# A change to a kernel

A Trainium2 kernel in raw Bass. Each change is traced through the code before it is run; then its result is given, and at the end why.

## The inputs

From the reference program:

~~~python
D_MODEL = 1024
BATCH = 1
SEQ = 256
DEPTH = 2
N_MIXERS = 2
N_A_LAYERS = (DEPTH + N_MIXERS - 1) // N_MIXERS
N_B_LAYERS = DEPTH // N_MIXERS
ATTN_HEAD_DIM = 128
ATTN_HEADS = D_MODEL // ATTN_HEAD_DIM
MOBA_BLOCK = 256
MOBA_TOPK = 3
Q_CHUNK = 128
ROPE_THETA = 10000.0
SSM_EXPAND = 2
SSM_D_INNER = SSM_EXPAND * D_MODEL
SSM_HEAD_DIM = 64
SSM_HEADS = SSM_D_INNER // SSM_HEAD_DIM
SSM_GROUPS = 8
SSM_HEADS_PER_GROUP = SSM_HEADS // SSM_GROUPS
SSM_STATE = 128
SSM_CONV = 4
SSM_CHUNK = 128
SSM_CONV_DIM = SSM_D_INNER + 2 * SSM_GROUPS * SSM_STATE
SSM_IN_DIM = SSM_D_INNER + SSM_CONV_DIM + SSM_HEADS
D_FF = 2816
EPS = 1e-6
DEPTH_2 = 1
HG_HEADS = 8
HG_DK = 128
HG_DV = D_MODEL // HG_HEADS
HG_CHUNK = 64
RET_HEADS = 8
RET_DV = D_MODEL // RET_HEADS
RET_DK = RET_DV // 2
RET_CHUNK = 128
ROPE_BASE = 10000.0
HG_Q = HG_HEADS * HG_DK
HG_V = HG_HEADS * HG_DV
RET_Q = RET_HEADS * RET_DK
RET_V = RET_HEADS * RET_DV
D_IN = sum(SPLITS)
_drawn_inputs = setup_inputs
def setup_inputs(seed=0):
    out = dict(first_inputs(seed))
    for name, value in second_inputs(seed + 1).items():
        if name != "x":
            out[name + "_2"] = value
    return out
def setup_inputs(seed=0):
    import zlib
    import numpy as np
    out = dict(_drawn_inputs(seed))
    spreads = {}
    factors = {'attn_q_norm': 4.641,
     'attn_k_norm': 5.414,
     'ssm_conv_b': 3.041,
     'norm_g_2': 6.492,
     'b_ada_2': 6.115,
     'hg_lb_logits_2': 8.0,
     'hg_norm_g_2': 8.0,
     'ret_norm_g_2': 8.0}
    for name, (base, spread) in spreads.items():
        noise = np.random.default_rng([zlib.crc32(name.encode()), seed]).standard_normal(out[name].shape)
        drawn = base * np.exp(spread * noise) if base else spread * noise
        out[name] = __import__('jax').numpy.asarray(drawn.astype(out[name].dtype))
    for name, factor in factors.items():
        out[name] = (out[name] * factor).astype(out[name].dtype)
    return out
~~~

## The kernel

This version passes the check below. Parts that the changes do not touch are left out, as marked.

~~~python
from contextlib import ExitStack
import numpy as np
import concourse.bass as bass
from concourse import mybir
F32 = mybir.dt.float32
R32 = mybir.dt.float32r
I32 = mybir.dt.int32
U32 = mybir.dt.uint32
ALU = mybir.AluOpType
ACT = mybir.ActivationFunctionType
X_AXIS = mybir.AxisListType.X
P = 128
SEQ = 256
TT = SEQ // P
# ... lines 15 to 19 left out
EPS = 1e-6
HEADS = 8
HD = 128
SCALE = HD ** -0.5
HALF = HD // 2
MASKED = -1e30
DI = 2048
GROUPS = 8
SH = 32
HPG = SH // GROUPS
SP = DI // SH
NB = GROUPS * 128
CONVD = DI + 2 * NB
TAPS = 4
GW = DI // GROUPS
KI = DI // P
HG_C = 64
LEVELS = 6
RH = 8
RDK = 64
RHALF = RDK // 2
SLOTS = 3
BUSY_BEFORE_X, BUSY_AFTER_X = 10, 4
BUSY_BEFORE_XN = 14
UNIT = 4 * 512
PARTS = 2
TWO_PI_HI = 6.28125
TWO_PI_MID = float(np.round((2 * np.pi - TWO_PI_HI) * 2 ** 20) / 2 ** 20)
TWO_PI_LO = float(2 * np.pi - TWO_PI_HI - TWO_PI_MID)
ROUND = 1.5 * 2.0 ** 23
def first_constants():
    i = np.arange(P)
    ident = np.eye(P)
    causal = np.where(i[None, :] <= i[:, None], 0.0, MASKED)
    runsum = (i[:, None] <= i[None, :]) * 1.0
    freq = np.broadcast_to(10000.0 ** (-np.arange(HALF) / HALF), (P, HALF))
    head = i[:, None]
    group_of_head = (head // HPG == np.arange(GROUPS)) * 1.0
    head_in_group = (head % HPG == np.arange(HPG)) * 1.0
    return np.concatenate([ident, causal, causal.T, runsum, np.ones((P, P)), freq, group_of_head, head_in_group],
                          1).astype(np.float32)
FIRST = {"ident": (0, P), "causal": (P, P), "causal_t": (2 * P, P), "runsum": (3 * P, P), "ones": (4 * P, P),
         "freq": (5 * P, HALF), "group_of_head": (5 * P + HALF, GROUPS), "head_in_group": (5 * P + HALF + GROUPS, HPG)}
FIRST_W = 5 * P + HALF + GROUPS + HPG
# ... lines 64 to 73 stand in the diff
    decay = np.concatenate([np.where(rel >= 0, np.exp(g * np.maximum(rel, 0)), 0.0) * RDK ** -0.5 for g in gamma], 1)
    xi = np.concatenate([np.exp(gamma[2 * j + (i[:, None] >= RDK)] * (t + 1.0)) for j in range(RH // 2)], 1)
    zeta = np.exp(gamma[None, :] * (P - 1.0 - i[:, None])) * RDK ** -0.5
    inv = 1.0 / (10000.0 ** np.linspace(0.0, 1.0, RHALF))
    ang = np.arange(SEQ)[:, None] * inv.astype(np.float32).astype(np.float64)[None, :]
    cos = np.cos(ang).reshape(TT, P, RHALF).transpose(1, 0, 2).reshape(P, TT * RHALF)
    sin = np.sin(ang).reshape(TT, P, RHALF).transpose(1, 0, 2).reshape(P, TT * RHALF)
# ... lines 81 to 87 stand in the diff
SECOND_W = _at
ROWS, _at = {}, 0
for _name, _n in (("ffn1_norm", 16), ("mix_norm", 16), ("ffn2_norm", 16), ("norm_g_2", 8), ("ssm_norm", 16),
                  ("ssm_conv_b", 32), ("c_2", 8), ("hg_lb_logits_2", 16)):
    ROWS[_name] = (_at, _n)
    _at += _n
assert _at == P
STAGES = [("ffn1_0", 3 * NFC), ("qkv", 12), ("wo", 4), ("ffn2_0", 3 * NFC), ("ffn1_1", 3 * NFC), ("ssm_xbc", 10),
          ("ssm_dt", 1), ("ssm_xbc_last", 6), ("ssm_z", 8), ("ssm_out", 8), ("ffn2_1", 3 * NFC), ("in2", 36),
          ("out2", 4)]
FFNS = ("ffn1_0", "ffn2_0", "ffn1_1", "ffn2_1")
FIRST_UNIT, UNITS = {}, 0
for _name, _n in STAGES:
    FIRST_UNIT[_name] = UNITS
    UNITS += _n
def place(unit, step=0, per=0):
    return unit + per * step, unit % SLOTS, unit // SLOTS + per // SLOTS * step
def build(nc, w, out):
    with ExitStack() as ctx:
        sems = {}
        def sem(name):
            if name not in sems:
                sems[name] = ctx.enter_context(nc.semaphore(name))
            return sems[name]
        counts = {}
        def in_order(engine, name):
            def order(*instructions):
                for i in instructions:
                    i.then_inc(sem(name), 1)
                counts[name] = counts.get(name, 0) + len(instructions)
                engine.wait_ge(sem(name), counts[name])
            return order
        top = [-(-nc.sbuf_base // 64) * 64]
        def at(offset, name, shape, dt=F32):
            t = nc.alloc_sbuf_tensor_at(name, shape, dt, offset=offset)
            size = int(np.prod(shape[1:])) * 4
            assert offset + size <= nc.sbuf_usable_end, (name, offset + size - nc.sbuf_usable_end)
            return t, offset + -(-size // 64) * 64
        def keep(name, shape, dt=F32):
            t, top[0] = at(top[0], name, shape, dt)
            return t
        def region(start):
            end = [start]
            def take(name, shape, dt=F32):
                t, end[0] = at(end[0], name, shape, dt)
# ... lines 133 to 143 left out
        last_hidT_hi, _ = at(ffn_tiles, "last_hidT_hi", [P, 2, SEQ], R32)
        last_hidT_lo, _ = at(ffn_tiles + 4 * TT * FC, "last_hidT_lo", [P, 2, SEQ], R32)
# ... lines 146 to 159 left out
        WORK = top[0]
        psum = ctx.enter_context(nc.psum_tensor("psum", [P, 8, 512], F32))
# ... lines 162 to 179 left out
        r, r_end = region(WORK)
        oT_hi = (r("oT_hi", [P, 4, SEQ], R32), hT_hi[:, 4:8, :])
        oT_lo = (r("oT_lo", [P, 4, SEQ], R32), hT_lo[:, 4:8, :])
        r, r_end = region(WORK + 8192)
# ... lines 184 to 193 left out
        qk_ss = r("qk_ss", [P, TT, 2 * HEADS])
        qk_ms = r("qk_ms", [P, TT, 2 * HEADS])
        qk_rstd = r("qk_rstd", [P, TT, 2 * HEADS])
# ... lines 197 to 201 left out
        top_s = r("top_s", [P, HEADS, TT])
        bias_s = r("bias_s", [P, HEADS, TT])
        sum_s = r("sum_s", [P, HEADS, TT])
        inv_s = r("inv_s", [P, HEADS, TT])
        assert max(r_end[0], start_end[0]) <= late_start
        r, r_end = region(WORK)
        conv = r("conv", [P, 2, 4, SEQ])
        r, r_end = region(WORK)
        cum_late = r("cum_late", [P, 2 * HPG, SEQ])
        z = r("z", [P, TT, DI])
        y = r("y", [P, TT, DI])
        r2, r2_end = region(r_end[0])
        xs = r("xs", [P, TT, DI])
        bcT = r("bcT", [P, 2 * GROUPS, SEQ])
        b_rows = r("b_rows", [P, GROUPS, P])
        yT_hi = r2("yT_hi", [P, KI, SEQ], R32)
        yT_lo = r2("yT_lo", [P, KI, SEQ], R32)
        r2, r2_end = region(r_end[0])
        xT = r("xT", [P, 2, 4, SEQ])
        xdt = r2("xdt", [P, 2, HPG, SP])
        x_decayed = r2("x_decayed", [P, HPG, SP])
        x_skip = r2("x_skip", [P, 2, HPG, SP])
        states = r2("states", [P, 2, GW])
        head_rows = r2("head_rows", [P, SEQ])
        per_head = {n: r(n, [P, SH]) for n in ("dt_bias", "a_rate", "d_skip", "end_decay", "start_decay")}
        per_token = {n: r(n, [P, TT, SH]) for n in ("dt_raw", "dt_exp", "dt_a", "dt_b", "dt_s", "dt_p", "dt", "a_dt",
                                                    "a_sum")}
        cum_early = r("cum_early", [P, 2 * HPG, SEQ])
        cum_dram = nc.dram_tensor("cum_rows", [SH, SEQ], F32, kind="Internal")
        y_ss = r("y_ss", [P, TT, GROUPS])
        y_ms = r("y_ms", [P, TT, GROUPS])
        y_rstd = r("y_rstd", [P, TT, GROUPS])
        assert r2_end[0] <= r_end[0]
        second = {}
        r, r_end = region(WORK)
        for zone in ("exp", "pair", "query", "key", "sum", "value", "ret_qk", "ret_v", "out_gate"):
            second[zone] = r_end[0]
            r_end[0] += 8192
        second["att"] = ffn_tiles
        def zoned(zone, name, shape, dt=F32, offset=0):
            return at(second[zone] + offset, name, shape, dt)[0]
        ada_in = zoned("pair", "ada_in", [P, 2, 3 * D])
        ada_term = zoned("sum", "ada_term", [P, 3 * D])
        ada = zoned("sum", "ada", [P, 3 * D], offset=12 * D)
        b_ada = zoned("ret_v", "b_ada", [1, 3 * D])
        h_tmp = zoned("pair", "h_tmp", [P, KD, SEQ])
        hg_exp = zoned("exp", "hg_exp", [P, HEADS, SEQ])
        hg_pair = zoned("pair", "hg_pair", [P, HEADS, SEQ])
        hg_q = zoned("query", "hg_q", [P, HEADS, SEQ])
# ... lines 251 to 257 stand in the diff
        out_a = zoned("key", "out_a", [P, TT, D])
        square_a = zoned("exp", "square_a", [P, TT, D])
        ret_qk = zoned("ret_qk", "ret_qk", [P, TT, 2, D // 2])
        ret_v = zoned("ret_v", "ret_v", [P, TT, D])
        ret_T = zoned("pair", "ret_T", [P, RH // 2, 2, SEQ])
        ret_q_cross = zoned("att", "ret_q_cross", [P, RH // 2, P])
        ret_k_end = zoned("att", "ret_k_end", [P, RH, RDK], offset=2048)
        ret_state = zoned("att", "ret_state", [P, RH // 2, P], offset=4096)
        ret_att = zoned("sum", "ret_att", [P, RH * TT, P])
        out_b = zoned("exp", "out_b", [P, TT, D])
        square_b = zoned("sum", "square_b", [P, TT, D])
        gate_a = zoned("out_gate", "gate_a", [P, TT, D])
        gate_b = zoned("query", "gate_b", [P, TT, D])
        mT_hi = zoned("pair", "mT_hi", [P, KD, SEQ], R32)
        mT_lo = zoned("value", "mT_lo", [P, KD, SEQ], R32)
        scaled = zoned("key", "scaled", [P, TT, D])
        const2_at = r_end[0]
        const2 = r("const2", [P, SECOND_W])
        rot = at(const2_at, "rot", [P, 3, RH, RHALF])[0]
        gain_row = r("gain_row", [P, D])
        sig = r("sig", [P, TT, 512])
        lb = r("lb", [P, HEADS])
        lb_rest = r("lb_rest", [P, HEADS])
        lb_top = r("lb_top", [P, HEADS])
        lb_e = r("lb_e", [P, 2, HEADS])
        hg_last = r("hg_last", [P, HEADS, SEQ // HG_C])
        head_ss = r("head_ss", [P, 2, TT * HEADS])
        head_ms = r("head_ms", [P, 2, TT * HEADS])
        head_rstd = r("head_rstd", [P, 2, TT * HEADS])
        def c2(name):
            a, n = SECOND[name]
            return const2[:, a:a + n]
        def halves_of(name, k0, n0, width=512):
            src = w[name][0].rearrange("(k p) n -> p k n", p=P)
            return [(k, src[:, k0 + k:k0 + k + 2, n0:n0 + width]) for k in (0, 2)]
        def load_unit(sp, unit, halves, step=0, per=0):
            n, slot, turn = place(unit, step, per)
            if unit >= SLOTS:
                sp.wait_ge(sem("lo_ready"), n - (SLOTS - 1))
            for dst, src in halves:
                sp.dma_start(dst, src).then_inc(sem(f"landed_{slot}"), 16)
        def split_hi(act, unit, step=0, per=0):
            if unit >= UNITS:
                return
            n, slot, turn = place(unit, step, per)
            act.wait_ge(sem(f"landed_{slot}"), 16 * PARTS * (turn + 1))
            if unit >= SLOTS:
                act.wait_ge(sem("unit_used"), n - (SLOTS - 1))
            act.activation(w_hi[:, slot, :], raw[:, slot, :], ACT.Copy).then_inc(sem("hi_ready"), 1)
        def split_lo(dve, unit, step=0, per=0):
            if unit >= UNITS:
                return
            n, slot, _ = place(unit, step, per)
            dve.wait_ge(sem("hi_ready"), n + 1)
            dve.tensor_tensor(w_lo[:, slot, :], raw[:, slot, :], w_hi[:, slot, :].bitcast(F32), ALU.subtract)\
               .then_inc(sem("lo_ready"), 1)
        def raw_unit(slot):
            return raw[:, slot, :].rearrange("p (k n) -> p k n", k=4)
        def load_linear(sp, stage, name, n0, k0s, chunks):
            u = FIRST_UNIT[stage]
            for c in range(chunks):
                for k0 in k0s:
                    slot = u % SLOTS
                    load_unit(sp, u, [(raw_unit(slot)[:, k:k + 2, :], src)
                                      for k, src in halves_of(name, k0, n0 + 512 * c)])
                    u += 1
# ... lines 324 to 347 left out
        def turned_chunk(pe, unit, banks, ready=None, between=None):
            for j in range(2):
                hi, lo = use_unit(pe, unit + j)
                for kk in range(4):
# ... lines 352 to 354 left out
                    for c in range(4):
                        to = psum[:, banks[c // 2], (c % 2) * SEQ:(c % 2 + 1) * SEQ]
                        a, b = hi[:, kk, c * P:(c + 1) * P], lo[:, kk, c * P:(c + 1) * P]
                        pe.matmul(to, a, hT_hi[:, k, :], start=k == 0 and c % 2 == 0, stop=False, skip_group_check=True)
                        pe.matmul(to, a, hT_lo[:, k, :], start=False, stop=False, skip_group_check=True)
                        m = pe.matmul(to, b, hT_hi[:, k, :], start=False, stop=k == KD - 1, skip_group_check=True)
# ... lines 361 to 434 left out
        def ffn_sp(sp, f, names, layer):
# ... lines 436 to 453 left out
            def down_rows(u, c, step=0, per=0):
                dst = raw[:, u % SLOTS, :].rearrange("p (k n) -> p k n", k=2)
                rows = down[:, bass.ds(c, 1), :, :].rearrange("p c k n -> p (c k) n")
                load_unit(sp, u, [(dst[:, k:k + 1, :], rows[:, k:k + 1, :]) for k in range(2)], step, per)
# ... lines 458 to 649 left out
        def angles_pool(pool):
# ... lines 651 to 655 left out
            order(pool.tensor_scalar(turns[:, 0, :, :], angle[:, 0, :, :], 1 / (2 * np.pi), 0.0, ALU.mult, ALU.add),
                  pool.tensor_scalar(turns[:, 1, :, :], angle[:, 1, :, :], 1 / (2 * np.pi), 0.25, ALU.mult, ALU.add))
# ... lines 658 to 662 left out
            order(pool.tensor_scalar(angle[:, 1, :, :], angle[:, 1, :, :], np.pi / 2, 0.0, ALU.add, ALU.add))
# ... lines 664 to 760 left out
        def rope_tables_dve(dve):
            dve.wait_ge(sem("trig"), 1)
            sin, cos = trig[:, 0, :, :], trig[:, 1, :, :]
            for g, name in enumerate(("q", "k")):
                for part, half, table, sign, h in (("cos", 0, cos, 1.0, 0), ("cos", 1, cos, 1.0, 1),
                                                   ("sin", 0, sin, -1.0, 1), ("sin", 1, sin, 1.0, 0)):
                    gain = gains[:, g:g + 1, h * HALF:(h + 1) * HALF].broadcast_to([P, TT, HALF])
                    dve.scalar_tensor_tensor(rope_c[name, part][:, :, half, :], table, sign, gain, ALU.mult, ALU.mult)\
# ... lines 769 to 795 left out
        HEAD_SLOTS = HEADS + 3
        def head_in(slot, step):
            h = slot - step
            return h if 0 <= h < HEADS else None
# ... lines 800 to 811 left out
        def attn_pe(pe):
# ... lines 813 to 823 left out
            def wo_tile(j, k):
# ... lines 825 to 827 left out
                for t in range(TT):
# ... lines 829 to 832 left out
                    m = pe.matmul(to, b, hi[:, k % 4, :], start=False, stop=k == HEADS - 1)
# ... lines 834 to 953 left out
        def by_head(table):
            return table.unsqueeze(2).broadcast_to([P, TT, 4, table.shape[2]])
# ... lines 956 to 988 left out
        def rope_dve(dve, c):
# ... lines 990 to 999 left out
            else:
                order(dve.tensor_tensor(rope_a[:, :, :, :], rope_a[:, :, :, :], rope_b[:, :, :, :], ALU.add))
                dve.wait_ge(sem("qk_rstd"), c + 1)
                r_ = qk_rstd[:, :, 4 * c:4 * c + 4].unsqueeze(3).broadcast_to([P, TT, 4, HD])
                dve.tensor_tensor(both, rope_a[:, :, :, :], r_, ALU.mult).then_inc(sem("roped"), 1)
        def bias_dve(dve, slot):
            order = in_order(dve, "vector_order")
            h = head_in(slot, 1)
            if h is not None:
                dve.wait_ge(sem("scores"), h + 1)
                diagonal = psum[:, 5, 0:3 * P].rearrange("p (b k) -> p b k", k=P)[:, 0:3:2, :]
                order(dve.tensor_tensor(diagonal, diagonal, c1("causal").unsqueeze(1).broadcast_to([P, 2, P]), ALU.add))
# ... lines 1012 to 1065 left out
        def ssm_pe(pe):
# ... lines 1067 to 1119 left out
            def scores(i):
# ... lines 1121 to 1123 left out
                else:
                    pe.wait_ge(sem("rows"), X_CHUNKS + B_CHUNKS)
                    pe.wait_ge(sem("xbc"), 4 * CHUNKS)
                ts = slice(t * P, (t + 1) * P)
                pe.matmul(psum[:, 4 + i % 2, 0:P], bcT[:, g, ts], bcT[:, GROUPS + g, ts], start=True, stop=True)\
# ... lines 1129 to 1135 left out
            def outputs(i):
# ... lines 1137 to 1142 left out
                bank = psum[:, 6 + i % 2, :]
                for hh in range(HPG):
                    m = pe.matmul(bank[:, hh * SP:(hh + 1) * SP], cum(i)[:, hh, :], xdt[:, i % 2, hh, :],
                                  start=True, stop=True)
                if t:
                    m = pe.matmul(bank[:, GW:2 * GW], bcT[:, GROUPS + g, P:SEQ], states[:, g % 2, :],
                                  start=True, stop=True)
                m.then_inc(sem("ssm_out"), 1)
            def turn_y(q):
# ... lines 1152 to 1156 left out
                for kk in range(4):
                    k, b = 4 * q + kk, 2 + 2 * (q % 2) + kk // 2
                    for t in range(TT):
                        at_ = (kk % 2) * SEQ + t * P
                        m = pe.transpose(psum[:, b, at_:at_ + P], y[:, t, k * P:(k + 1) * P], ident)
# ... lines 1162 to 1186 left out
        def ssm_turn(pe, c):
            pe.wait_ge(sem("xbc"), 4 * (c + 1))
            if c:
                pe.wait_ge(sem("rows"), c)
# ... lines 1191 to 1197 left out
        def ssm_act(act):
            norm_act(act, 4, ("mix_norm", KD), False, FIRST_UNIT["ssm_xbc"] - 1 + SLOTS)
            def copy_rows(c):
                act.wait_ge(sem("rows_ready"), c + 1)
                if c < X_CHUNKS:
                    act.activation(xs[:, :, 512 * c:512 * (c + 1)], psum[:, 4:6, :], ACT.Copy).then_inc(sem("rows"), 1)
                else:
                    g = 4 * (c - X_CHUNKS)
                    act.activation(b_rows[:, g:g + 4, :], psum[:, 4, :].rearrange("p (g n) -> p g n", g=4), ACT.Copy)\
                       .then_inc(sem("rows"), 1)
            for c in range(CHUNKS):
                if c == DT_CHUNK:
                    act.wait_ge(sem("unit_used"), FIRST_UNIT["ssm_dt"] + 1)
                    act.wait_ge(sem("rows"), X_CHUNKS)
# ... lines 1212 to 1250 left out
            def exps(i):
                act.wait_ge(sem("ssm_diff"), HPG * (i + 1))
                act.activation(cum(i), cum(i), ACT.Exp).then_inc(sem("decay"), 1)
# ... lines 1254 to 1312 left out
        def ssm_pool(pool):
# ... lines 1314 to 1325 left out
            pool.wait_ge(sem("rows"), X_CHUNKS)
# ... lines 1327 to 1356 left out
        def by_channel(ap):
            return ap.unsqueeze(2).broadcast_to([P, HPG, SP])
        def ssm_dve(dve):
# ... lines 1360 to 1362 left out
            across = lambda ap: ap.unsqueeze(1).broadcast_to([P, TT, SH])
            for c in range(CHUNKS):
# ... lines 1365 to 1401 left out
                for j in range(2):
                    dve.wait_ge(sem("conv_first"), 4 * c + 2 * j + 2)
                    for back in range(1, TAPS):
                        steps = []
                        for i in (2 * j, 2 * j + 1):
# ... lines 1407 to 1409 left out
                            steps.append(dve.scalar_tensor_tensor(to, src, taps[:, tap:tap + 1], to, ALU.mult, ALU.add))
# ... lines 1411 to 1416 left out
            def differences(i):
                g, t = divmod(i, TT)
                dve.wait_ge(sem(f"cum_in_{g // 2 % 2}"), 16 * (g // 4 + 1))
                for hh in range(HPG):
                    h = HPG * g + hh
                    dve.scalar_tensor_tensor(cum(i)[:, hh, :], cum(i)[:, hh, :],
                                             per_token["a_sum"][:, t, h:h + 1], c1("causal_t"),
                                             ALU.subtract, ALU.add).then_inc(sem("ssm_diff"), 1)
            def weigh(i):
                dve.wait_ge(sem("decay"), i + 1)
                dve.wait_ge(sem("ssm_scores"), i + 1)
                dve.tensor_tensor(cum(i), cum(i), psum[:, 4 + i % 2, 0:P].unsqueeze(1).broadcast_to([P, HPG, P]),
# ... lines 1429 to 1436 left out
            def finish(i):
# ... lines 1438 to 1442 left out
                bank = psum[:, 6 + i % 2, :]
                inside = bank[:, 0:GW].rearrange("p (h d) -> p h d", d=SP)
# ... lines 1445 to 1447 left out
                else:
                    y_order(dve.tensor_tensor(to, bank[:, GW:2 * GW].rearrange("p (h d) -> p h d", d=SP),
# ... lines 1450 to 1484 left out
        STEPS = 2 * (LEVELS + 1)
        K_ROWS, STATES_12, STATE_3, OUT_A, RET_TURN, RET_SCORES, RET_STATE, OUT_B = range(STEPS + 3, STEPS + 11)
# ... lines 1487 to 1498 left out
        def second_pe(pe):
# ... lines 1500 to 1507 left out
            for i in range(TICKS):
                c, j = NT + i // 2, i % 2
                if j == 0:
                    pe.wait_ge(sem("in2_out"), c - 1)
                hi, lo = use_unit(pe, u + 2 * NT + i)
                for kk in range(4):
                    k = 4 * j + kk
                    for t in range(TT):
                        to = psum[:, pair_banks(c)[t], :]
                        a, b = hT_hi[:, k, t * P:(t + 1) * P], hT_lo[:, k, t * P:(t + 1) * P]
                        pe.matmul(to, a, hi[:, kk, :], start=k == 0, stop=False)
                        pe.matmul(to, a, lo[:, kk, :], start=False, stop=False)
                        m = pe.matmul(to, b, hi[:, kk, :], start=False, stop=k == KD - 1)
                m.then_inc(sem("unit_used"), 1)
                second_pe_tick(pe, i)
            def turn_m(half):
                pe.wait_ge(sem("m"), half + 1)
                for k in range(4 * half, 4 * half + 4):
                    for t in range(TT):
                        a = (k % 2) * SEQ + t * P
                        m = pe.transpose(psum[:, 4 + k // 2, a:a + P], out_a[:, t, k * P:(k + 1) * P], ident)
                    m.then_inc(sem("m_turned"), 1)
            u = FIRST_UNIT["out2"]
            for n in range(2):
                turn_m(n)
                pe.wait_ge(sem("in2_out"), len(CHUNKS2) - 1 + n)
                linear_unit(pe, u + n, 0, KD, mT_hi, mT_lo, pair_banks(n), ("mT", 0))
            linear_unit(pe, u + 2, 4, KD, mT_hi, mT_lo, pair_banks(0), ("mT", 0))
            hi, lo = use_unit(pe, u + 3)
            for t in range(TT):
                to = psum[:, pair_banks(1)[t], :]
                for kk in range(4):
                    a, b = mT_hi[:, 4 + kk, t * P:(t + 1) * P], mT_lo[:, 4 + kk, t * P:(t + 1) * P]
                    pe.matmul(to, a, hi[:, kk, :], start=False, stop=False)
                    pe.matmul(to, a, lo[:, kk, :], start=False, stop=False)
                    m = pe.matmul(to, b, hi[:, kk, :], start=False, stop=kk == 3)
                m.then_inc(sem("unit_used" if t else "out_part"), 1)
        def second_pe_tick(pe, i):
            s = i - 1
            if 0 <= s < STEPS:
                level, half = divmod(s, 2)
                if level:
                    pe.wait_ge(sem("hg_pair"), 2 * (s - 1))
                else:
# ... lines 1552 to 1565 stand in the diff
                pe.wait_ge(sem("hg_att"), STEPS)
                for n in range(HEADS * TT):
                    h, t = divmod(n, TT)
                    m = pe.transpose(psum[:, 4 + n // 4, n % 4 * P:(n % 4 + 1) * P],
                                     hg_k[:, h, t * P:(t + 1) * P], ident)
# ... lines 1571 to 1601 stand in the diff
                for j in range(RH // 2):
                    for a in range(2):
                        for t in range(TT):
                            at_ = a * SEQ + t * P
                            m = pe.transpose(psum[:, 4 + j, at_:at_ + P], ret_qk[:, t, a, j * P:(j + 1) * P], ident)
                    m.then_inc(sem("ret_turned"), 1)
            if i == RET_SCORES:
                pe.wait_ge(sem("ret_T"), 4)
                for n in range(RH * TT):
                    j, odd, t = n // 4, n // 2 % 2, n % 2
                    rows, ts = slice(odd * RDK, (odd + 1) * RDK), slice(t * P, (t + 1) * P)
                    at_ = j % 2 * SEQ + t * P
                    m = pe.matmul(psum[:, 4 + 2 * odd + j // 2, at_:at_ + P], ret_T[rows, j, 1, ts],
                                  ret_T[rows, j, 0, ts], start=True, stop=True)
                m.then_inc(sem("ret_scores"), 1)
            if i == RET_STATE:
                pe.wait_ge(sem("ret_att"), 4)
                pe.wait_ge(sem("ret_k_end"), 1)
                for h in range(RH):
                    rows = slice(h % 2 * RDK, (h % 2 + 1) * RDK)
                    m = pe.matmul(psum[rows, 4, h // 2 * P:(h // 2 + 1) * P], ret_k_end[:, h, :],
                                  ret_v[:, 0, h * P:(h + 1) * P], start=True, stop=True)
                m.then_inc(sem("ret_state_ready"), 1)
            if i == OUT_B:
                pe.wait_ge(sem("ret_state"), 1)
                pe.wait_ge(sem("ret_q_cross"), 1)
                for t in range(TT):
                    for h in range(RH):
                        bank = psum[:, 4 + 2 * t + h % 2, h // 2 * P:(h // 2 + 1) * P]
                        m = pe.matmul(bank, ret_att[:, h * TT + t, :], ret_v[:, t, h * P:(h + 1) * P],
                                      start=h < 2, stop=t == 0, skip_group_check=True)
                    for h in range(RH if t else 0):
                        rows = slice(h % 2 * RDK, (h % 2 + 1) * RDK)
                        bank = psum[:, 4 + 2 * t + h % 2, h // 2 * P:(h // 2 + 1) * P]
                        m = pe.matmul(bank, ret_q_cross[rows, h // 2, :], ret_state[rows, h // 2, :],
                                      start=False, stop=True, skip_group_check=True)
                    m.then_inc(sem("out_b_ready"), 1)
        def second_loads(act):
            act.dma_start(const2[:, :], w["second_constants"]).then_inc(sem("const2_in"), 16)
            act.dma_start(gain_row[:, :], w["hg_norm_g_2"][0].partition_broadcast(P)).then_inc(sem("gain_a_in"), 16)
        def blocks_of(ap, size):
            return ap.rearrange("p h (n b) -> p (h n) b", b=size)
        def second_act(act):
            norm_act(act, 6, None, False, FIRST_UNIT["in2"] - 1 + SLOTS)
# ... lines 1646 to 1663 left out
            def leave(c):
# ... lines 1665 to 1668 left out
                if c < NT:
                    hs = slice(4 * (c % 2), 4 * (c % 2) + 4)
                    to = hg_q if c < 2 else hg_k
                    act.activation(to[:, hs, :], src.rearrange("p b (h n) -> p (b h) n", h=2),
                                   ACT.Silu if c < 2 else ACT.Sigmoid).then_inc(sem("in2_out"), 1)
                elif n0 < HG_Z:
                    act.activation(hg_v[:, :, cs], src, ACT.Copy).then_inc(sem("in2_out"), 1)
# ... lines 1676 to 1681 left out
                elif n0 < GA:
                    act.wait_ge(sem("out_a_ready"), TT)
# ... lines 1684 to 1693 left out
            for half in range(2):
                act.wait_ge(sem("hg_f"), 4 * half + 4)
                act.wait_ge(sem("hg_k"), half + 1)
                hs = slice(4 * half, 4 * half + 4)
                act.activation(hg_b[:, hs, :], hg_b[:, hs, :], ACT.Ln).then_inc(sem("hg_log"), 1)
            def hi_of_m(half):
                for k in range(4 * half, 4 * half + 4):
# ... lines 1701 to 1719 left out
        def second_act_tick(act, i):
# ... lines 1721 to 1725 left out
            if i == STEPS + 1:
                act.wait_ge(sem("hg_pair"), 2 * (STEPS - 2))
                act.activation(hg_exp[:, :, :], hg_b[:, :, :], ACT.Exp).then_inc(sem("hg_ends"), 1)
                act.activation(hg_last[:, :, :], blocks_of(hg_b[:, :, :], HG_C)[:, :, HG_C - 1].rearrange(
                    "p (h c) -> p h c", h=HEADS), ACT.Exp).then_inc(sem("hg_ends"), 1)
# ... lines 1731 to 1733 left out
            if i == K_ROWS + 1:
                for b in range(2):
                    act.wait_ge(sem("hg_k_turned"), b + 1)
                    act.activation(hg_k_rows[:, 8 * b:8 * b + 8, :],
                                   psum[:, 4 + 2 * b:6 + 2 * b, :].rearrange("p b (n c) -> p (b n) c", c=P), ACT.Copy)\
                       .then_inc(sem("hg_k_rows"), 1)
            if i == STATES_12 + 1:
                act.wait_ge(sem("hg_updates"), 1)
                act.activation(hg_s[0][:, :, :], psum[:, 4:6, :].rearrange("p b (h e) -> p (b h) e", e=P), ACT.Copy)\
                   .then_inc(sem("hg_s1"), 1)
            if i == OUT_A + 1:
                for t in range(TT):
                    act.wait_ge(sem("out_a_ready"), t + 1)
# ... lines 1747 to 1770 left out
        def second_pool(pool):
            norm_pool(pool, 6)
            pool.wait_ge(sem("hT"), 7 * KD)
            pool.memset(hg_att[:, :, :], 0.0).then_inc(sem("att_clear"), 1)
            for s in range(2, STEPS):
                level, half = divmod(s, 2)
                size, hs = 2 ** level, slice(4 * half, 4 * half + 4)
                mid = size // 2
                b, e = blocks_of(hg_b[:, hs, :], size), blocks_of(hg_exp[:, hs, :], size)
                ref = b[:, :, mid - 1:mid].broadcast_to([P, 4 * SEQ // size, mid])
                pool.wait_ge(sem("hg_b"), 4 * half + 4)
                if s >= 4:
                    pool.wait_ge(sem("hg_pair"), 2 * (s - 3))
# ... lines 1784 to 1786 left out
            b, e = blocks_of(hg_b[:, :, :], HG_C), blocks_of(hg_exp[:, :, :], HG_C)
            pool.tensor_tensor(e, b[:, :, HG_C - 1:HG_C].broadcast_to([P, HEADS * SEQ // HG_C, HG_C]), b, ALU.subtract)\
                .then_inc(sem("hg_end_diff"), 1)
            pool.wait_ge(sem("hg_att"), STEPS)
            pool.wait_ge(sem("in2_out"), NT + 4)
            order = in_order(pool, "gpsimd_order")
            for a in range(2):
                for t in range(TT):
                    v = ret_qk[:, t, a, :].rearrange("p (h d) -> p h d", d=RDK)
                    one, two = v[:, :, 0:RHALF], v[:, :, RHALF:RDK]
                    cos, sin = (c2(n)[:, t * RHALF:(t + 1) * RHALF].unsqueeze(1).broadcast_to([P, RH, RHALF])
                                for n in ("cos", "sin"))
                    order(pool.tensor_tensor(rot[:, 0, :, :], one, cos, ALU.mult),
                          pool.tensor_tensor(rot[:, 1, :, :], two, sin, ALU.mult),
                          pool.tensor_tensor(rot[:, 2, :, :], one, sin, ALU.mult))
                    order(pool.tensor_tensor(one, rot[:, 0, :, :], rot[:, 1, :, :], ALU.subtract))
                    order(pool.tensor_tensor(rot[:, 0, :, :], two, cos, ALU.mult))
                    pool.tensor_tensor(two, rot[:, 0, :, :], rot[:, 2, :, :], ALU.add).then_inc(sem("ret_rotated"), 1)
# ... lines 1805 to 1811 left out
            pool.wait_ge(sem("out_a_ready"), TT)
            pool.tensor_tensor(ret_k_end[:, :, :], ret_qk[:, 0, 1, :].rearrange("p (h d) -> p h d", d=RDK),
                               c2("zeta").unsqueeze(2).broadcast_to([P, RH, RDK]), ALU.mult)\
                .then_inc(sem("ret_k_end"), 1)
            pool.wait_ge(sem("ret_T"), 4)
            pool.tensor_tensor(ret_q_cross[:, :, :], ret_T[:, :, 0, P:SEQ], c2("xi").rearrange("p (j t) -> p j t", t=P),
# ... lines 1818 to 1831 left out
            for t in range(TT):
                ts = slice(t, t + 1)
                pool.wait_ge(sem("sumsq"), 4 * 7 + 2 + t + 1)
                order(pool.tensor_tensor(meansq[:, ts], sumsq[:, 0, ts], sumsq[:, 1, ts], ALU.add))
                order(pool.tensor_scalar(meansq[:, ts], meansq[:, ts], 1.0 / D, EPS, ALU.mult, ALU.add))
                pool.tensor_tensor(rstd[:, ts], meansq[:, ts], neg_half[:, ts], ALU.pow).then_inc(sem("rstd"), 1)
        def across_tokens(row):
            return row.unsqueeze(1).broadcast_to([P, TT, row.shape[1]])
        def head_rstd_pool(pool, a):
# ... lines 1841 to 1843 left out
            pool.tensor_tensor(head_rstd[:, a, :], head_ms[:, a, :], neg_half[:, 0:TT * HEADS], ALU.pow)\
                .then_inc(sem("head_rstd"), 1)
        def second_dve(dve):
            l0, l1 = col("hg_lb_logits_2", 0, HEADS), col("hg_lb_logits_2", HEADS, HEADS)
# ... lines 1848 to 1875 left out
            for c in range(NT):
                split_lo(dve, u + 2 * c + SLOTS)
                split_lo(dve, u + 2 * c + 1 + SLOTS)
                if c >= 2:
                    half = c - 2
                    dve.wait_ge(sem("in2_out"), c + 1)
                    for h in range(4 * half, 4 * half + 4):
                        dve.tensor_scalar(hg_b[:, h, :], hg_k[:, h, :], lb_rest[:, h:h + 1], lb[:, h:h + 1],
                                          ALU.mult, ALU.add).then_inc(sem("hg_f"), 1)
                    dve.wait_ge(sem("hg_f"), 4 * half + 4)
                    hs = slice(4 * half, 4 * half + 4)
                    dve.tensor_scalar(hg_k[:, hs, :], hg_b[:, hs, :], -1.0, 1.0, ALU.mult, ALU.add)\
                       .then_inc(sem("hg_k"), 1)
            dve.wait_ge(sem("const2_in"), 16)
            dve.wait_ge(sem("att_clear"), 1)
            for half in range(2):
                dve.wait_ge(sem("hg_log"), half + 1)
                for h in range(4 * half, 4 * half + 4):
                    dve.tensor_tensor_scan(hg_b[:, h, :], c2("keep"), hg_b[:, h, :], 0.0, ALU.mult, ALU.add)\
# ... lines 1895 to 1940 left out
            dve.tensor_tensor(to, to, sig[:, :, :], ALU.mult).then_inc(sem("gated"), 1)
        def lo_of_m(dve, half):
            for k in range(4 * half, 4 * half + 4):
                dve.wait_ge(sem("mT_hi"), (k | 1) + 1)
                dve.tensor_tensor(mT_lo[:, k, :], psum[:, 4 + k // 2, (k % 2) * SEQ:(k % 2 + 1) * SEQ],
                                  mT_hi[:, k, :].bitcast(F32), ALU.subtract).then_inc(sem("mT"), 1)
        def mix(dve, c, half):
            cs = slice(512 * half, 512 * (half + 1))
            gate(dve, c)
            order = in_order(dve, "vector_order")
            dve.wait_ge(sem("gated"), 3 + half)
            b = out_b[:, :, cs]
            order(dve.tensor_tensor(b, b, gate_b[:, :, cs], ALU.mult))
            dve.tensor_tensor(out_a[:, :, cs], out_a[:, :, cs], b, ALU.add).then_inc(sem("m"), 1)
        def normed(dve, a, buf, other, halves=(0, 1)):
            order = in_order(dve, "vector_order")
            dve.wait_ge(sem("head_rstd"), a + 1)
            for h in halves:
                cs = slice(512 * h, 512 * (h + 1))
                v = buf[:, :, cs].rearrange("p t (h d) -> p t h d", d=HD)
                r_ = head_rstd[:, a, :].rearrange("p (t h) -> p t h", t=TT)[:, :, 4 * h:4 * h + 4]
                order(dve.tensor_tensor(v, v, r_.unsqueeze(3).broadcast_to([P, TT, 4, HD]), ALU.mult))
            if other is not None:
                dve.wait_ge(sem("gained"), 2)
                order(dve.tensor_tensor(buf[:, :, :], buf[:, :, :], other[:, :, :], ALU.mult))
        def head_squares(dve, a, squares):
            for t in range(TT):
                dve.wait_ge(sem("square_" + "ab"[a]), t + 1)
                dve.tensor_reduce(head_ss[:, a, t * HEADS:(t + 1) * HEADS],
                                  squares[:, t, :].rearrange("p (h d) -> p h d", d=HD), X_AXIS, ALU.add)\
                   .then_inc(sem("head_ss"), 1)
        def second_dve_tick(dve, i):
            s = i - 1
            if 2 <= s < STEPS:
                level, half = divmod(s, 2)
                size, hs = 2 ** level, slice(4 * half, 4 * half + 4)
                mid = size // 2
                e, k, q, to = (blocks_of(v[:, hs, :], size) for v in (hg_exp, hg_k, hg_q, hg_pair))
                dve.wait_ge(sem("hg_exp"), s - 1)
                if s >= 4:
                    dve.wait_ge(sem("hg_products"), s - 1)
                dve.tensor_tensor(to[:, :, 0:mid], k[:, :, 0:mid], e[:, :, 0:mid], ALU.mult).then_inc(sem("hg_pair"), 1)
                dve.tensor_tensor(to[:, :, mid:size], q[:, :, mid:size], e[:, :, mid:size], ALU.mult)\
                   .then_inc(sem("hg_pair"), 1)
# ... lines 1985 to 1996 stand in the diff
                dve.tensor_tensor(hg_q[:, :, :], hg_q[:, :, :], hg_exp[:, :, :], ALU.mult).then_inc(sem("hg_decayed"), 1)
            if i == STEPS + 2:
                dve.wait_ge(sem("hg_exp_end"), 1)
                dve.tensor_tensor(hg_k[:, :, :], hg_k[:, :, :], hg_exp[:, :, :], ALU.mult).then_inc(sem("hg_decayed"), 1)
            for c, tick in ((1, STATES_12 + 1), (2, STATE_3 + 1)):
                if i == tick:
                    dve.wait_ge(sem("hg_updates"), c + 1)
                    dve.wait_ge(sem("hg_s1"), 1)
                    dve.wait_ge(sem("hg_ends"), 2)
                    if c == 2:
                        dve.wait_ge(sem("hg_s"), HEADS)
                    for h in range(HEADS):
                        dve.scalar_tensor_tensor(hg_s[c][:, h, :], hg_s[c - 1][:, h, :], hg_last[:, h, c:c + 1],
                                                 psum[:, 4 + 2 * (c % 2) + h // 4, h % 4 * P:(h % 4 + 1) * P],
                                                 ALU.mult, ALU.add).then_inc(sem("hg_s"), 1)
            if i == OUT_A + 1:
                head_squares(dve, 0, square_a)
            if i == RET_SCORES + 1:
                dve.wait_ge(sem("ret_scores"), 1)
                by_parity = ret_att[:, :, :].rearrange("p (j a t) l -> p a j t l", a=2, t=TT)
                decays = c2("decay").rearrange("p (j a t) -> p a j t", a=2, t=P)
                for b in range(4):
                    js = slice(2 * (b % 2), 2 * (b % 2) + 2)
                    dve.tensor_tensor(by_parity[:, b // 2, js, :, :],
                                      psum[:, 4 + b, :].rearrange("p (j t l) -> p j t l", j=2, t=TT),
                                      decays[:, b // 2, js, :].unsqueeze(2).broadcast_to([P, 2, TT, P]), ALU.mult)\
                       .then_inc(sem("ret_att"), 1)
            if i == RET_STATE + 1:
                normed(dve, 0, out_a, gate_a)
            if i == OUT_B + 1:
                head_squares(dve, 1, square_b)
        block = ctx.enter_context(nc.Block())
        FFN1 = ("ffn1_w_gate", "ffn1_w_up", "ffn1_w_down")
        FFN2 = ("ffn2_w_gate", "ffn2_w_up", "ffn2_w_down")
        @block.sync
        def _(sp):
            start_sp(sp)
            ffn_sp(sp, "ffn1_0", FFN1, 0)
            attn_sp(sp)
            ffn_sp(sp, "ffn2_0", FFN2, 0)
            ffn_sp(sp, "ffn1_1", FFN1, 1)
            ssm_sp(sp)
            ffn_sp(sp, "ffn2_1", FFN2, 1)
            second_sp(sp)
# ... lines 2041 to 2099 left out
def kernel(**inputs):
# ... lines 2101 to 2103 left out
    arrays = {name: np.ascontiguousarray(inputs[name]) for name in INPUTS}
# ... lines 2105 to 2113 left out
~~~

## The check

Each version is built for the chip and then run in the instruction-level simulator with its race detector on. The run must end, and the outputs must be finite and agree with the reference within bounds. A version can fail by a data race, a semaphore race, a deadlock, NaN or inf, wrong values, a read of memory that it has not written, or a refusal by the build. The simulator fills memory that was never written with NaN and refuses most reads of bytes that still belong to an earlier tile.

## Change 1, to the kernel above

~~~diff
--- before.py
+++ after.py
@@ -64,10 +64,11 @@
 def second_constants():
     i = np.arange(P)
     s, t = i[:, None], i[None, :]
-    masks = [s == t]
+    own = i[:, None] // HG_C * HG_C + np.arange(HG_C)[None, :]
+    masks = [s == own]
     for level in range(1, LEVELS + 1):
         b, h = 2 ** level, 2 ** (level - 1)
-        masks.append((s // b == t // b) & (s % b < h) & (t % b >= h))
+        masks.append((s // b == own // b) & (s % b < h) & (own % b >= h))
     masks = np.concatenate([m * 1.0 for m in masks], 1)
     gamma = np.log(1.0 - 2.0 ** (-5.0 - np.arange(RH)))
     rel = t - s
@@ -81,7 +82,7 @@
     keep = np.broadcast_to((np.arange(SEQ) % HG_C != 0) * 1.0, (P, SEQ))
     return np.concatenate([masks, decay, xi, zeta, cos, sin, keep], 1).astype(np.float32)
 SECOND, _at = {}, 0
-for _name, _w in (("levels", (LEVELS + 1) * P), ("decay", RH * P), ("xi", RH // 2 * P), ("zeta", RH),
+for _name, _w in (("levels", (LEVELS + 1) * HG_C), ("decay", RH * P), ("xi", RH // 2 * P), ("zeta", RH),
                   ("cos", TT * RHALF), ("sin", TT * RHALF), ("keep", SEQ)):
     SECOND[_name] = (_at, _w)
     _at += _w
@@ -251,7 +252,7 @@
         hg_k = zoned("key", "hg_k", [P, HEADS, SEQ])
         hg_b = zoned("sum", "hg_b", [P, HEADS, SEQ])
         hg_v = zoned("value", "hg_v", [P, TT, D])
-        hg_att = zoned("att", "hg_att", [P, HEADS * TT, P])
+        hg_att = zoned("att", "hg_att", [P, HEADS * TT, HG_C])
         hg_k_rows = zoned("pair", "hg_k_rows", [P, HEADS * TT, P])
         hg_s = [zoned("sum", "hg_s1", [P, HEADS, P]), zoned("sum", "hg_s2", [P, HEADS, P], offset=4096),
                 zoned("exp", "hg_s3", [P, HEADS, P])]
@@ -1552,14 +1553,13 @@
                     pe.wait_ge(sem("hg_k"), half + 1)
                 if s >= 2:
                     pe.wait_ge(sem("hg_att"), s - 1)
-                for hh in range(4):
-                    h = 4 * half + hh
-                    for t in range(TT):
-                        ts = slice(t * P, (t + 1) * P)
-                        a, b = (hg_pair, hg_pair) if level else (hg_k, hg_q)
-                        at_ = (hh % 2) * SEQ + t * P
-                        m = pe.matmul(psum[:, 4 + 2 * half + hh // 2, at_:at_ + P], a[:, h, ts], b[:, h, ts],
-                                      start=True, stop=True)
+                a, b = (hg_pair, hg_pair) if level else (hg_k, hg_q)
+                for n in range(4 * TT):
+                    h, t = 4 * half + n // TT, n % TT
+                    for c in range(2):
+                        cs = slice(t * P + c * HG_C, t * P + (c + 1) * HG_C)
+                        m = pe.matmul(psum[c * HG_C:(c + 1) * HG_C, 4 + 2 * half, n * HG_C:(n + 1) * HG_C],
+                                      a[:, h, cs], b[:, h, cs], start=True, stop=True)
                 m.then_inc(sem("hg_products"), 1)
             if i == K_ROWS:
                 pe.wait_ge(sem("hg_decayed"), 2)
@@ -1571,31 +1571,38 @@
                     if n % 8 == 7:
                         m.then_inc(sem("hg_k_turned"), 1)
             if i in (STATES_12, STATE_3):
-                for c in ((0, 1) if i == STATES_12 else (2,)):
-                    t, rows = c // 2, slice(c % 2 * HG_C, (c % 2 + 1) * HG_C)
-                    pe.wait_ge(sem("hg_k_rows"), 2)
-                    if c == 2:
-                        pe.wait_ge(sem("hg_s1"), 1)
-                    for h in range(HEADS):
+                pe.wait_ge(sem("hg_k_rows"), 2)
+                if i == STATE_3:
+                    pe.wait_ge(sem("hg_s1"), 1)
+                for h in range(HEADS):
+                    for c in ((0, 1) if i == STATES_12 else (2,)):
+                        t, rows = c // 2, slice(c % 2 * HG_C, (c % 2 + 1) * HG_C)
                         m = pe.matmul(psum[:, 4 + 2 * (c % 2) + h // 4, h % 4 * P:(h % 4 + 1) * P],
                                       hg_k_rows[rows, h * TT + t, :], hg_v[rows, t, h * P:(h + 1) * P],
                                       start=True, stop=True)
-                    m.then_inc(sem("hg_updates"), 1)
+                m.then_inc(sem("hg_updates"), 2 if i == STATES_12 else 1)
             if i == OUT_A:
                 pe.wait_ge(sem("hg_decayed"), 1)
-                pe.wait_ge(sem("hg_s"), 2 * HEADS)
-                for t in range(TT):
+                def from_state(c, h):
+                    rows = slice(c % 2 * HG_C, (c % 2 + 1) * HG_C)
+                    bank = psum[rows, 4 + 2 * (c // 2) + h // 4, h % 4 * P:(h % 4 + 1) * P]
+                    return pe.matmul(bank, hg_q[:, h, c * HG_C:(c + 1) * HG_C], hg_s[c - 1][:, h, :],
+                                     start=False, stop=True, skip_group_check=True)
+                for t in (1, 0):
+                    pe.wait_ge(sem("hg_s"), HEADS * (2 - t))
                     for h in range(HEADS):
-                        bank = psum[:, 4 + 2 * t + h // 4, h % 4 * P:(h % 4 + 1) * P]
-                        pe.matmul(bank, hg_att[:, h * TT + t, :], hg_v[:, t, h * P:(h + 1) * P], start=h % 4 == 0,
-                                  stop=False, skip_group_check=True)
-                    for c in ((1,) if t == 0 else (2, 3)):
-                        rows = slice(c % 2 * HG_C, (c % 2 + 1) * HG_C)
-                        for h in range(HEADS):
-                            bank = psum[:, 4 + 2 * t + h // 4, h % 4 * P:(h % 4 + 1) * P]
-                            m = pe.matmul(bank[rows, :], hg_q[:, h, c * HG_C:(c + 1) * HG_C], hg_s[c - 1][:, h, :],
-                                          start=False, stop=True, skip_group_check=True)
-                    m.then_inc(sem("out_a_ready"), 1)
+                        for c in range(2):
+                            rows = slice(c * HG_C, (c + 1) * HG_C)
+                            pe.matmul(psum[rows, 4 + 2 * t + h // 4, h % 4 * P:(h % 4 + 1) * P],
+                                      hg_att[rows, h * TT + t, :], hg_v[rows, t, h * P:(h + 1) * P],
+                                      start=h % 4 == 0, stop=False, skip_group_check=True)
+                for h in range(HEADS):
+                    m = from_state(1, h)
+                    from_state(2, h)
+                m.then_inc(sem("out_a_ready"), 1)
+                for h in range(HEADS):
+                    m = from_state(3, h)
+                m.then_inc(sem("out_a_ready"), 1)
             if i == RET_TURN:
                 pe.wait_ge(sem("out_a"), TT)
                 pe.wait_ge(sem("ret_rotated"), 4)
@@ -1985,12 +1992,13 @@
             s = i - 2
             if 0 <= s < STEPS:
                 level, half = divmod(s, 2)
-                mask = c2("levels")[:, level * P:(level + 1) * P].bitcast(U32).unsqueeze(1).broadcast_to([P, 8, P])
+                mask = c2("levels")[:, level * HG_C:(level + 1) * HG_C].bitcast(U32).unsqueeze(1)\
+                                   .broadcast_to([P, 8, HG_C])
                 dve.wait_ge(sem("hg_products"), s + 1)
                 if level:
                     dve.wait_ge(sem("hg_att"), s - 1)
                 dve.copy_predicated(hg_att[:, 8 * half:8 * half + 8, :], mask,
-                                    psum[:, 4 + 2 * half:6 + 2 * half, :].rearrange("p b (n t) -> p (b n) t", t=P))\
+                                    psum[:, 4 + 2 * half, :].rearrange("p (n t) -> p n t", t=HG_C))\
                    .then_inc(sem("hg_att"), 1)
             if i == STEPS + 1:
                 dve.wait_ge(sem("hg_ends"), 1)
~~~

### Trace

1. The diff, hunk by hunk.
 - `second_constants`: masks become [128, 64], indexed by `own`.
 - `SECOND`: "levels" goes from 7*128 to 7*64 columns, so every later constant and `SECOND_W` move down 448 columns.
 - `hg_att`: [P, 16, 128] becomes [P, 16, 64], in zone "att".
 - Level products: two 64-row matmuls per head and tile into bank 4 or 6, with `hg_products` as before.
 - State updates: h becomes the outer loop, and `hg_updates` gets one increment of 2, then one of 1.
 - OUT_A: matmuls over 64-row blocks, t=1 before t=0, waits on `hg_s` at 8 then 16, two increments of `out_a_ready`.
 - `copy_predicated`: one PSUM bank and a 64-wide mask.

2. Masks. Rows s are 0..127 and `own` is `i // 64 * 64 + arange(64)`. Row 5 has own 0..63 and row 70 has own 64..127. Level 0 gives `s == own`, one 1 per row. Level 6 has b=64, h=32: s in the lower half of its block and own in the upper half. Old masks never crossed a 64 block, since the largest b is 64, so nothing is lost. `t` is still defined for `rel = t - s`. Seven masks of 64 columns make 448, which matches `(LEVELS + 1) * HG_C`.

3. Level products. For s=0 (level 0, half 0), n runs 0..7, h = n//2, t = n%2. For n=0, c=0 the output is partitions 0..63, bank 4, columns 0..63; c=1 goes to partitions 64..127 from tokens 64..127. For n=7, h=3, t=1, columns are 448..511, inside the 2 KiB bank. Half 1 uses bank 6. Each output is M=64 at start partition 0 or 64, a legal column tile, with K=128. Each is a single `start=True` matmul; clearing bits over bank and quadrants does not remove the data of neighbours. Does a new write at s overtake the copy of s-2 from the same bank? `pe.wait_ge(sem("hg_att"), s - 1)` needs copies 0..s-2 done, so it closes.

4. The copy. `psum[:, 4 + 2 * half, :]` viewed as 8 by 64 matches `hg_att[:, 8*half:8*half+8, :]`, with index 8*half + n = h*TT + t. Mask [P, 8, 64] has the same shape. The final copies, s=12 and 13, use columns 384..447 of "levels". `att_clear` is waited on before any copy, so every element of `hg_att` has been written. Closed.

5. State updates. For h=0: c=0 reads rows 0..63 and writes bank 4; c=1 reads rows 64..127 and writes bank 6. Different row tiles of one tiling mode may not write one bank and quadrant at once; here the banks differ (4/5 against 6/7). The last matmul is c=1, h=7, and the Trainium skill (TensorE) says matmuls complete in program order, so its increment covers both chunks. ACT waits for 1, DVE for 2 then 3: the counts 2 and 3 satisfy all of them. Is an increment of 2 legal on a matmul? The skill's overview gives compute semaphores increments of 1, and no printed line shows a check that refuses 2. A small build risk is left. STATE_3 writes banks 4 and 5 after `hg_s1` is 1, when ACT has copied them.

6. OUT_A. For t=1 the wait is `hg_s` at least 8: DVE has finished its c=1 reads of banks 6 and 7, and those are the banks t=1 writes. For t=0 the wait is 16: DVE has finished the c=2 reads of banks 4 and 5. Row block c reads `hg_att[rows]` and `hg_v[rows]` and writes partitions `rows`, so row tiles 0 and 64 write disjoint quadrants. `start=h % 4 == 0` clears each pair of quadrants separately, before the other three heads write there; those overwrite at clear bits. `from_state(1)` adds to bank 4/5 rows 64..127, `from_state(2)` to bank 6/7 rows 0..63, `from_state(3)` to rows 64..127. Chunk 0 needs no state. `hg_s[0]` was covered by the STATE_3 wait on `hg_s1`, `hg_s[1]` by 8 and `hg_s[2]` by 16.

7. `out_a_ready`. The first increment rides on `from_state(1, 7)`, the last write into banks 4/5. ACT then reads t=0 while PE writes only banks 6/7. The second rides on `from_state(3, 7)`. Total 2 equals TT. Closed.

8. `hg_att` now ends at 4096 bytes of "att". `ret_q_cross` and `ret_k_end` are written after `out_a_ready` reaches TT, when the last `hg_att` read is complete. `ret_state` at offset 4096 lies past it. Closed.

9. Who else relied on the width of "levels"? The line `rot = at(const2_at, "rot", [P, 3, RH, RHALF])[0]` places `rot` on the start of `const2`. Its size is 3*8*32*4 = 3072 bytes per partition. Formerly "levels" took 7*128*4 = 3584 bytes, so `rot` stayed inside masks that are dead once `hg_att` reaches STEPS. Now "levels" takes 7*64*4 = 1792 bytes, and "decay" begins at byte 1792. `rot` covers bytes 1792..3071 of it: 320 columns, all of the decay for heads 0 and 1 and half of head 2.

10. Is the decay read after those writes? Pool writes `rot[:, 0..2]` for all four (a, t) pairs after `pool.wait_ge(sem("hg_att"), STEPS)`, and increments `ret_rotated` to 4. `rot[:, 1, :, :]` is bytes 1024..2047 and `rot[:, 2, :, :]` bytes 2048..3071, so both reach decay. DVE reads `c2("decay")` at RET_SCORES + 1 after `ret_scores`. PE raises that after `ret_T`, which follows the turning, which waited on `ret_rotated` 4. The read certainly comes after the overwrite.

11. Is this a race instead? Pool's writes, `ret_rotated`, PE's turning and scores, then DVE's wait form an ordered chain. The DMA into `const2` precedes too: DVE waits `const2_in` before the copies behind `hg_att`. So the accesses are ordered, and the contents are finite products `two*sin` and `one*sin`, plus the tail of that slot. No NaN arises from them.

12. Effect. `ret_att` for heads 0 and 1 and part of head 2 is the score times leftover rotary products instead of masked decay. The causal zeros are gone as well, so later tokens leak in. The per-head normalisation does not undo this, and `ret_norm_g_2` is scaled by 8. "xi", "zeta", "cos", "sin" and "keep" lie beyond byte 3072 and stay intact.

13. Weighing. The new matmul blocks, the bank reuse and the semaphore counts close. The certain fault on every schedule is the overlap of `rot` with the shrunken table's neighbour, ordered and finite. The increment of 2 is only a slight chance of a build refusal. The forecast is a run that ends with wrong values.

Verdict before the run: it gives wrong values (chance of passing: 4 in 100).

### Result

The version read memory that it had not written, or went out of bounds.

~~~text
RuntimeError: Attempt to read data for sbuf tensor const2_168 (id: 125) accessed memory that's potentially conflicting with
  - rot_169 (line 123, 
~~~

## Trying a fix

Steps 9 and 10 found it: `const2_168` is the table, `rot_169` the scratch over "decay". The simulator refused the stale-owner read instead of returning products; the message is cut after line 123. `rot` needs 3072 bytes dead until rotation ends; "att" from byte 4096 supplies them.

~~~diff
--- before.py
+++ after.py
@@ -275,5 +275,5 @@
         const2_at = r_end[0]
         const2 = r("const2", [P, SECOND_W])
-        rot = at(const2_at, "rot", [P, 3, RH, RHALF])[0]
+        rot = zoned("att", "rot", [P, 3, RH, RHALF], offset=4096)
         gain_row = r("gain_row", [P, D])
         sig = r("sig", [P, TT, 512])
~~~

`rot` takes bytes 4096 to 7167 of "att", past the shrunken `hg_att` and inside its former 8192 bytes, so no table column is overwritten. It shares bytes with `ret_state`, whose write likely waits on `ret_state_ready`; that follows `ret_scores` and all four `ret_rotated` increments. No space is added. The left-out writer of `ret_state` and later users of the new matmul order are the remaining risks, both small. Chance of passing: 88 in 100.

The patched version passed the check.

The run confirms that giving `rot` bytes 4096 to 7167 of "att" cures the fault and leaves the narrowed masks whole; nothing was run on a chip. It adds no wait. `rot` now shares bytes 4096 to 6143 with `ret_state`, whose writer is left out, so the order the forecast gives was a guess; the race detector passed it. `const2_at` stays behind, with no printed use. The change's other hunks were only run together.

## Why change 1 failed

The rule comes from the check's text and the message: most reads through one tensor of bytes that another has since taken are refused. Before the change "levels" was 3584 bytes, so `rot` covered only masks, and these are dead once `hg_att` reaches `STEPS`, which Pool waits for. The message prints no reading instruction; the likely one is the first `ret_att` multiplication, `b == 0`, which takes the decay of heads 0 and 2, both overlapped. By the code a chip would be harmed too: the ordered writes put rotary products in place of decay factors (not run).

The trace in hindsight. Steps 9 and 10 reached the cause with the right bytes and the right chain. The error is in what step 13 concludes from that. Step 11 asks only "Is this a race instead?" and shows that the accesses are ordered and the contents finite, from which step 13 forecasts "a run that ends with wrong values". It was assumed that the simulator would hand over the new bytes. The check's own text says that it "refuses most reads of bytes that still belong to an earlier tile", and the printed line makes `rot` a separate tensor on `const2`'s bytes; here the read under the name `const2` is stopped before any value is compared. Step 12 describes what a chip would compute, which the simulator never reaches.

Step 6 closes the two row tiles on disjoint quadrants. The Trainium skill's PSUM page measures that collision per bank and quadrant, but also quotes a guide that forbids different row tiles the same bank at once, so the step closed more firmly than that page allows. The patched version keeps those matmuls.

To carry over. When a constant table shrinks, recompute the extent of every buffer laid over it by address and see whether a live neighbour has slid underneath. If a later read under the table's name meets bytes the overlay wrote, forecast the checker's refusal before wrong values.
